# A change to a kernel

A Trainium2 kernel in Tile. Each change is traced through the code before it is run; then its result is given, and at the end why.

## The inputs

From the reference program:

~~~python
D_MODEL = 1024
BATCH = 1
SEQ = 256
DEPTH = 4
GRID_W = 64
CTX_LEN = 256
N_MIXERS = 3
N_A = (DEPTH + 2) // 3
N_B = (DEPTH + 1) // 3
N_C = DEPTH // 3
NORM_EPS = 1e-6
ROPE_BASE = 10000.0
Q_BLOCK = 128
NEG_INF = -1e30
MOD_GAIN = 0.5
A_HEADS = 8
A_Q_RANK = 512
A_KV_RANK = 256
A_NOPE = 128
A_ROPE = 64
A_VDIM = 128
A_WIDTH = A_HEADS * A_VDIM
A_IN = A_Q_RANK + A_KV_RANK + A_ROPE + A_WIDTH
B_HEADS = 16
B_KV_HEADS = 4
B_GROUP = B_HEADS // B_KV_HEADS
B_HDIM = 64
B_WINDOW = 128
B_BLOCK = 128
B_WIDTH = B_HEADS * B_HDIM
B_KVW = B_KV_HEADS * B_HDIM
B_IN = B_WIDTH + 2 * B_KVW + B_WIDTH
C_WIDTH = D_MODEL
C_ORDER = 2
C_SHORT = 3
C_BANDS = 16
C_EMB = 1 + 2 * C_BANDS
C_FFN = 64
C_TARGET = 1e-2
C_FAST = 0.3
C_SLOW = 1.5
C_MIN_DECAY = math.log(C_TARGET) / C_SLOW
C_MAX_DECAY = math.log(C_TARGET) / C_FAST
C_FILTER_GAIN = 0.1
C_IN = (C_ORDER + 1) * C_WIDTH + C_WIDTH
DEPTH_2 = 1
CHUNK = 64
D_POOL = D_MODEL // 2
POOL_WINDOWS = (2, 4, 8, 16)
D_MLSTM = D_MODEL // 2
def setup_inputs(seed=0):
    out = dict(first_inputs(seed))
    for name, value in second_inputs(seed + 1).items():
        if name != "x":
            out[name + "_2"] = value
    return out
def setup_inputs(seed=0):
    import zlib
    import numpy as np
    out = dict(_drawn_inputs(seed))
    spreads = {}
    factors = {'g_pre': 4.435,
     'g_post': 3.992,
     'a_g_q': 8.0,
     'a_g_kv': 3.86,
     'b_sink': 8.0,
     'c_conv_b': 3.661,
     'c_f_freq': 8.0,
     'b_rg_2': 15.549,
     'b_re_2': 41.656,
     'g_head_2': 4.256,
     'pool_scale_2': 3.17}
    for name, (base, spread) in spreads.items():
        noise = np.random.default_rng([zlib.crc32(name.encode()), seed]).standard_normal(out[name].shape)
        drawn = base * np.exp(spread * noise) if base else spread * noise
        out[name] = __import__('jax').numpy.asarray(drawn.astype(out[name].dtype))
    for name, factor in factors.items():
        out[name] = (out[name] * factor).astype(out[name].dtype)
    return out
~~~

## The kernel

This version passes the check below. Parts that the changes do not touch are left out, as marked.

~~~python
import contextlib
import math
from contextlib import ExitStack
import numpy as np
import concourse.bass as bass
import concourse.tile as tile
from concourse import mybir
from concourse._compat import with_exitstack
F32 = mybir.dt.float32
F32R = mybir.dt.float32r
BF16 = mybir.dt.bfloat16
I32 = mybir.dt.int32
# ... lines 13 to 17 left out
P = 128
# ... lines 19 to 21 left out
EPS = 1e-6
# ... lines 23 to 28 left out
_C_OFF = {}
# ... lines 30 to 35 left out
def _constants():
    f32 = np.float32
    c = np.zeros((P, NC_CONST), f32)
    def put(name, a):
        lo, hi = _C_OFF[name]
        a = np.asarray(a, np.float64).reshape(a.shape[0], -1)
        c[:a.shape[0], lo:hi] = a.astype(f32)
# ... lines 43 to 49 left out
    cc = np.concatenate([co, co], -1).reshape(2, P, 64).transpose(1, 0, 2)
    ss = np.concatenate([-si, si], -1).reshape(2, P, 64).transpose(1, 0, 2)
    put("ropec", cc)
    put("ropes", ss)
# ... lines 54 to 60 left out
    put("invcnt", np.broadcast_to(ic.reshape(1, 64), (P, 64)))
    put("iota", np.broadcast_to(np.arange(64.0)[None], (P, 64)))
# ... lines 63 to 91 left out
class _Builder:
    def __init__(self, tc, A, stack):
        self.tc, self.nc, self.A = tc, tc.nc, A
        E = stack.enter_context
        self.pers = E(tc.tile_pool(name="pers", bufs=1))
        self.sm = E(tc.tile_pool(name="sm", bufs=4))
        self.ps = E(tc.tile_pool(name="ps", bufs=1, space=PSUM))
# ... lines 99 to 102 left out
    def open_a(self, stack):
        tc = self.tc
        E = stack.enter_context
        self.big = E(tc.tile_pool(name="big", bufs=28))
        self.rawp = E(tc.tile_pool(name="rawp", bufs=3))
        self.wp = E(tc.tile_pool(name="wp", bufs=10))
        self.tmp = E(tc.tile_pool(name="tmp", bufs=1))
    def acc(self):
        return self.ps.tile([P, 512], F32, tag="acc", bufs=4, name="acc")
    def tp(self):
        return self.ps.tile([P, 512], F32, tag="tp", bufs=2, name="tp")
    def oo(self):
        return self.ps.tile([P, 512], F32, tag="oo", bufs=2, name="oo")
# ... lines 116 to 119 left out
    def small(self, n=8, tag="sm"):
        return self.sm.tile([P, 8], F32, tag=tag, name=tag)[:, 0:n]
# ... lines 122 to 133 left out
    def const(self, name, rows=P):
        lo, hi = _C_OFF[name]
        return self.cst[:rows, lo:hi]
    def setup(self):
# ... lines 138 to 143 left out
        def rowload(dst, b, specs, eng):
            off = 0
            for key, ap in specs:
                n = ap.shape[0]
                eng.dma_start(dst[off:off + n], ap)
                self.col[key] = b * P + off
                off += n
        rowload(first, 2, [("c", flat(A["c"])), ("c_ctx", A["c_ctx"].rearrange("(k p) -> k p", p=P))], nc.sync)
        self.cst = self.pers.tile([P, NC_KEEP], F32, name="cst")
        nc.scalar.dma_start(self.cst, A["k_const"][:, 0:NC_KEEP])
        self.ident = self.const("ident")
        self.cols = self.pers.tile([P, 3, P], F32, name="cols")
        self.colsf = self.cols.rearrange("p a b -> p (a b)")
        self.misc = self.bigrows(1, F32, 1024).at(0)
        self.ropes = self.misc[:, 256:512]
        cond = self.misc[:, 0:256].rearrange("p (k n) -> p k n", k=8)
        pin = self.tc.keep_in_program_order
        pin(nc.gpsimd.dma_start(first[16:112], flat(A["b_mod"])))
        pin(nc.gpsimd.memset(cond, 0.0))
        self.nhalf = self.pers.tile([P, 8], F32, name="nhalf")
        nc.gpsimd.memset(self.nhalf, -0.5)
        self.fb = self.sm.tile([P, 4], F32, tag="fb", bufs=1, name="fb")
        for i, nm in enumerate(("c_f_b1", "c_f_b2", "c_f_freq")):
            pin(nc.gpsimd.dma_start(self.fb[0:64, i:i + 1], A[nm].rearrange("a b -> b a")))
        def turn(b, src):
            n = src.shape[0]
            ps = self.tp()
            nc.tensor.transpose(ps[:, 0:n], src, self.ident[0:n, 0:n])
            nc.vector.tensor_copy(self.cols[:, b, 0:n], ps[:, 0:n])
        self.col["b_mod"] = 2 * P + 16
        turn(2, first)
        c0 = self.col["c"]
        cc = self.colsf[:, c0:c0 + 16]
        th = self.sm.tile([P, 16], F32, tag="cth", bufs=1, name="cth")
        nc.scalar.activation(th, cc, AF.Tanh, scale=0.5)
        nc.vector.tensor_scalar(th, th, 0.5, 0.5, op0=ALU.mult, op1=ALU.add)
# ... lines 180 to 182 left out
        self.junk = self.pers.tile([P, 512], BF16, name="junk")
# ... lines 184 to 187 left out
        def rest():
# ... lines 189 to 200 left out
            self.identr = self.pers.tile([P, P], F32R, name="identr")
            nc.scalar.activation(self.identr, self.ident, AF.Copy)
        return rest
    def late_constants(self):
# ... lines 205 to 211 left out
        self.selr = self.pers.tile([P, 2, P], F32R, name="selr")
# ... lines 213 to 215 left out
        self.identb = self.pers.tile([P, P], BF16, name="identb")
        pin(nc.vector.tensor_copy(self.identb, self.ident))
        self.trib = self.pers.tile([P, 2, P], BF16, name="trib")
        pin(nc.vector.tensor_copy(self.trib[:, 0], c3))
        nc.gpsimd.memset(self.trib[:, 1], 1.0)
        self.gffn8 = self.pers.tile([P, 8], F32, name="gffn8")
        pin(nc.gpsimd.dma_start(self.gffn8, A["g_ffn_2"].rearrange("l (p k) -> p (l k)", p=P)))
        self.sink = self.pers.tile([P, 16], F32, name="sink")
        pin(nc.gpsimd.dma_start(self.sink, A["b_sink"].broadcast_to([P, 16])))
        self.nsink = self.pers.tile([P, 16], F32, name="nsink")
# ... lines 226 to 229 left out
    def split(self, hi, lo, src):
        self.nc.scalar.activation(hi, src, AF.Copy)
        return self.nc.vector.tensor_tensor(lo, src, hi.bitcast(F32), op=ALU.subtract)
    def wchunk(self, apf, kt, n, scales=None):
# ... lines 234 to 236 left out
        for k0 in range(0, kt, kp):
# ... lines 238 to 240 left out
            lo = self.wp.tile([P, 1024], F32R, tag="w4", name="w4")[:, 0:m * n]
            self.due += self.pop
            src = apf(k0, m)
            dst = raw.rearrange("p (k n) -> p k n", k=m)
            if len(src.shape) == 4:
                dst = dst.rearrange("p k (h c) -> p k h c", h=src.shape[2])
                for q in range(m):
                    nc.sync.dma_start(dst[:, q], src[:, q])
            else:
                nc.sync.dma_start(dst, src)
            if scales is None:
                self.split(hi, lo, raw)
            else:
                for q in range(m):
                    sl = slice(q * n, (q + 1) * n)
                    sc = scales(k0 + q)
                    nc.scalar.activation(hi[:, sl], raw[:, sl], AF.Copy, scale=sc)
                    nc.vector.scalar_tensor_tensor(lo[:, sl], raw[:, sl], sc, hi[:, sl].bitcast(F32),
                                                   op0=ALU.mult, op1=ALU.subtract)
            for q in range(m):
                out.append((hi[:, q * n:(q + 1) * n], lo[:, q * n:(q + 1) * n]))
# ... lines 262 to 267 left out
        mm(ps, lh, rh, start=start, stop=False)
        mm(ps, lh, rl, start=False, stop=False)
        mm(ps, ll, rh, start=False, stop=stop)
# ... lines 271 to 289 left out
    def tileF(self, w, act, f, cols, ps, pick=None):
# ... lines 291 to 298 left out
    def projF(self, w, act, c0, c1, nf, evac, split=False):
        cols = [(c0, c1)] if not split else [(c0, (c0 + c1) // 2), ((c0 + c1) // 2, c1)]
        if split:
            accs = [self.acc() for _ in range(nf)]
            for c in cols:
                for f in range(nf):
                    self.tileF(w, act, f, [c], accs[f][:, c[0] - c0:c[1] - c0])
            for f in range(nf):
                evac(f, accs[f])
        else:
            for f in range(nf):
# ... lines 310 to 324 stand in the diff
            "mt": self.sm.tile([P, 2, 2, 8], F32, tag="mt", bufs=2, name="mt"),
            "G": self.sm.tile([P, 2, 8], F32, tag="mG", bufs=2, name="mG"),
        }
        def load(st, ci):
            c0 = ci * 256
            st["raw"] = []
            for kh in range(2):
                raw = (self.bigrows(1, F32, 1024).at(0) if ahead and ci < 8 else
                       self.rawp.tile([P, 1024], F32, tag="rawm", bufs=2, name="rawm"))
                raw = raw.rearrange("p (k n) -> p k n", k=4)
                self.mod_load = nc.sync.dma_start(raw, A["w_mod"][l][kh * 512:(kh + 1) * 512, c0:c0 + 256]
                                  .rearrange("(k p) n -> p k n", p=P))
                st["raw"].append(raw)
            if ci >= 8:
                if ci == 8:
                    m["gb"] = [self.bigrows(1, F32, 1024).at(0) for r in range(2)]
                g = self.t2()
# ... lines 342 to 348 stand in the diff
                for g in range(4):
                    nc.tensor.matmul(ps[32 * g:32 * g + 32], self.cond[:, 4 * kh + g, :], st["raw"][kh][:, g, :],
                                     start=kh == 0, stop=kh == 1)
            if ci < 8:
                st["ev"] = self.t2()[:, 0:256]
                nc.any.tensor_copy(st["ev"], ps)
            else:
                hl = self.t2(F32R)
                st["ev"] = hl[:, 0:256], hl[:, 256:512]
                self.split(*st["ev"], ps)
        def place(st, ci):
            ev = st["ev"]
            if ci < 8:
# ... lines 362 to 364 left out
                kind, k0 = 1 - ci // 4, ci % 4 * 2
                for r in range(2):
                    o = m["mt"][:, kind, r, k0:k0 + 2]
                    nc.vector.tensor_reduce(
                        o, tp.rearrange("p (f g j) -> p f g j", f=2, g=4)[:, :, :, r], axis=AX.X, op=ALU.add)
                    nc.vector.tensor_tensor(o, o, self.colap("b_mod", 24 * l + 2 * ci, 2), op=ALU.add)
                if ci == 7:
                    o = self.col["g_pre"] + 8 * l
                    for r in range(2):
                        nc.vector.scalar_tensor_tensor(m["G"][:, r, :], m["mt"][:, 0, r, :], 1.0,
                                                       self.colsf[:, o:o + 8], op0=ALU.add, op1=ALU.mult)
            else:
                gp, bb = st["g"]
                b = self.oo()
                for r in range(2):
                    br = b[:, r * 256:r * 256 + 256]
                    nc.tensor.matmul(br, self.selr[:, r, :], ev[0], start=True, stop=False)
                    nc.tensor.matmul(br, self.selr[:, r, :], ev[1], start=False, stop=True)
# ... lines 383 to 389 stand in the diff
        m["pre"] = [item(ci) for ci in range(8)]
        m["gate"] = [item(ci) for ci in range(8, 12)]
        return m
    def tr_split(self, src, s, nk, hi, lo, mod=None, k0=0, k1=None):
        nc = self.nc
        c = slice(s * 256, s * 256 + 256)
        for kp in range(k0, k1 or nk, 2):
            ps = self.tp()
            for kk in range(2):
                for t in range(2):
                    nc.tensor.transpose(ps[:, kk * 256 + t * P:kk * 256 + (t + 1) * P],
                                        src[t][:, (kp + kk) * P:(kp + kk + 1) * P], self.ident)
            ps3 = ps.rearrange("p (k n) -> p k n", k=2)
            h, l = hi.pair(kp)[:, :, c], lo.pair(kp)[:, :, c]
            if mod is None:
                self.split(h, l, ps3)
            else:
                G, Sh = mod
                t32 = self.t2()
                t3 = t32.rearrange("p (k n) -> p k n", k=2)
                for kk in range(2):
                    k = kp + kk
                    nc.scalar.activation(t3[:, kk], ps3[:, kk], AF.Identity, scale=G[:, k:k + 1],
                                         bias=0.0 if Sh is None else Sh[:, k:k + 1])
                nc.any.tensor_copy(h, t3)
                nc.vector.tensor_tensor(l, t3, h.bitcast(F32), op=ALU.subtract)
    def prenorm(self, s, G, Sh, hi, lo, col=None):
        nc = self.nc
        ss = self.small(2, "pn_ss")
# ... lines 419 to 425 stand in the diff
                if t:
                    nc.scalar.activation(xn[t][:, sl], self.resid[2 * s + t][:, sl], AF.Copy, scale=r[:, t:t + 1])
                else:
                    nc.vector.tensor_scalar(xn[t][:, sl], self.resid[2 * s + t][:, sl], r[:, t:t + 1], None, op0=ALU.mult)
        self.tr_split(xn, s if col is None else col, 8, hi, lo, (G, Sh))
    def outproj(self, w2, ohl, tiles, m, behind=None):
        nc = self.nc
        self.bg(len(self.q))
        gb = m["gb"]
        act = lambda k: (ohl[k // 4][0].at(k % 4), ohl[k // 4][1].at(k % 4))
        y0 = self.bigrows(4)
# ... lines 437 to 439 left out
                w = self.wcols(w2, 0, 512, 8)
        else:
            w = self.wcols(w2, 0, 512, 8)
        def ev0(t, ps):
            sst[t] = self.small(2, "op_ss")
            self.sumsq(ps, sst[t][:, 0:1])
            nc.vector.tensor_tensor(y0.at(t), ps, gb[1 - t // 2][:, 0:512], op=ALU.mult)
        self.projT(w, act, tiles, ev0)
        w = self.wcols(w2, 512, 512, 8)
        def ev1(t, ps):
            ss = sst[t]
# ... lines 451 to 459 stand in the diff
        self.projT(w, act, tiles, ev1, between=m["next"], serial=len(tiles) == 2)
    def rope(self, dst, src, t, nh):
        nc = self.nc
        c = self.ropes[:, t * 64:t * 64 + 64]
        s = self.ropes[:, P + t * 64:P + t * 64 + 64]
        d3 = dst.rearrange("p (h c) -> p h c", h=nh)
        s3 = src.rearrange("p (h c) -> p h c", h=nh)
        b = self.t2()[:, 0:nh * 64]
        b3 = b.rearrange("p (h c) -> p h c", h=nh)
        nc.vector.tensor_tensor(b3[:, :, 0:32], s3[:, :, 32:64], bc(s[:, 0:32], nh), op=ALU.mult)
        nc.vector.tensor_tensor(b3[:, :, 32:64], s3[:, :, 0:32], bc(s[:, 32:64], nh), op=ALU.mult)
        nc.vector.tensor_tensor(d3, s3, bc(c, nh), op=ALU.mult)
        nc.vector.tensor_tensor(dst, dst, b, op=ALU.add)
    def q_stack(self, src, s, nh, dst):
        nc = self.nc
        qs = []
        for t in range(2):
            a = self.t4(F32R).rearrange("p (h u c) -> p h u c", h=8, u=2)[:, 0:nh]
            s3 = src[t].rearrange("p (h c) -> p h c", h=nh)
# ... lines 479 to 487 left out
    def k_stack(self, src, s, nh, dst):
        nc = self.nc
        ks = []
        for t in range(2):
            a = self.t4(F32R).rearrange("p (h u c) -> p h u c", h=4, u=4)[:, 0:nh]
            s3 = src[t].rearrange("p (h c) -> p h c", h=nh)
            self.split(a[:, :, 0:2, :], a[:, :, 2:4, :], s3.unsqueeze(2).broadcast_to([P, nh, 2, 64]))
# ... lines 495 to 502 left out
    def softmax(self, S, n, scale, head=None):
        nc = self.nc
        mx = self.small(1, "sx_m")
        nc.vector.tensor_reduce(mx, S, axis=AX.X, op=ALU.max)
        nm = self.small(1, "sx_n")
        if head is None:
            nc.vector.tensor_scalar(nm, mx, -scale, None, op0=ALU.mult)
        else:
            nc.vector.tensor_scalar(nm, mx, -scale, self.nsink[:, head:head + 1], op0=ALU.mult, op1=ALU.min)
        p = self.t2()[:, 0:n]
        sm = self.small(1, "sx_s")
        nc.scalar.activation(p, S, AF.Exp, scale=scale, bias=nm, accum_out=sm)
        if head is not None:
            es = self.small(1, "sx_e")
            nc.scalar.activation(es, self.sink[:, head:head + 1], AF.Exp, bias=nm)
            nc.vector.tensor_tensor(sm, sm, es, op=ALU.add)
        r = self.small(1, "sx_r")
# ... lines 520 to 531 left out
    def pT2(self, p2, nk):
# ... lines 533 to 535 left out
        for t in range(2):
# ... lines 537 to 539 left out
            c = slice(t * P, (t + 1) * P)
            self.split(PT[0][:, :, c], PT[1][:, :, c], ps.rearrange("p (k n) -> p k n", k=4)[:, 0:nk])
        return PT
    def gate2(self, dst, ps):
        nc = self.nc
        th = self.t2()[:, 0:ps.free_size()]
        nc.scalar.activation(th, ps, AF.Tanh, scale=0.5)
        nc.vector.scalar_tensor_tensor(dst, th, 1.0, ps, op0=ALU.add, op1=ALU.mult)
    def mla(self, l, j, hh, hl, nxt):
        nc, A = self.nc, self.A
        full = l < 3
        act = lambda k: (hh.at(k), hl.at(k))
        w_in = A["a_w_in"][j]
        tiles = [0, 1, 2, 3] if full else [2, 3]
        q0 = 0 if full else 256
        scale = 192.0 ** -0.5
        streams = (0, 1) if full else (1,)
        cqh, cql = self.bigrows(4, F32R), self.bigrows(4, F32R)
# ... lines 558 to 565 stand in the diff
        def ev_cq(t, ps):
            normed(t, ps, 512, "q")
            if t % 2:
                self.tr_split([xn.pop(("q", t - 1)), xn.pop(("q", t))], t // 2, 4, cqh, cql)
        def project_q():
            w = self.wcols(w_in, 0, 512, 8)
            self.projT(w, act, tiles, ev_cq)
        if full:
            with self.tc.issue_after(self.ahead.ins):
                project_q()
            self.late_constants()
        ckh, ckl = self.bigrows(2, F32R), self.bigrows(2, F32R)
# ... lines 578 to 621 left out
        ws = head_weights(0)
        for hg in range(0, 8, 2):
            wqn, wkv = ws
# ... lines 625 to 633 left out
            if hg < 6:
                ws = head_weights(hg + 2)
            for hx in range(2):
                h = hg + hx
                for s in streams:
# ... lines 639 to 642 left out
                    for t in range(2):
                        S = self.acc()[:, 0:n]
                        tok = slice(s * 256 + t * P, s * 256 + (t + 1) * P)
# ... lines 646 to 649 left out
                        p2.append(self.softmax(S, n, scale))
                    PT = self.pT2(p2, n // P)
                    o = self.oo()[:, 0:256]
                    for k in range(n // P):
                        c = slice(hx * P, (hx + 1) * P)
# ... lines 655 to 658 left out
        for half in range(2):
            oh, ol = self.bigrows(4, F32R), self.bigrows(4, F32R)
            for kp in range(0, 4, 2):
                c = slice(q0, 512)
                self.split(oh.pair(kp)[:, :, c], ol.pair(kp)[:, :, c], gate.pair(half * 4 + kp)[:, :, c])
            ohl.append((oh, ol))
        self.outproj(wo, ohl, tiles, nxt)
    def swa(self, l, hh, hl, m):
# ... lines 667 to 671 left out
        scale = 64.0 ** -0.5
        def project_q(half):
# ... lines 674 to 684 left out
            w = self.wcols(w_in, 512 * half, 512, 8)
# ... lines 686 to 713 left out
        for hp in range(8):
# ... lines 715 to 718 left out
            for s in (0, 1):
                n = 512 if s else 256
                PTs = []
                for hx in range(2):
# ... lines 723 to 725 left out
                    for t in range(2):
                        S = self.acc()[:, 0:n]
                        tok = slice(s * 256 + t * P, s * 256 + (t + 1) * P)
# ... lines 729 to 734 left out
                        p2.append(self.softmax(S, n, scale, h))
# ... lines 736 to 747 left out
        for half in range(2):
            oh, ol = self.bigrows(4, F32R), self.bigrows(4, F32R)
            for kp in range(0, 4, 2):
                self.split(oh.pair(kp), ol.pair(kp), gates[half * 2 + kp // 2].pair(0))
# ... lines 752 to 765 left out
        nc.vector.tensor_scalar(a, ps, b, freq, op0=ALU.add, op1=ALU.mult)
# ... lines 767 to 774 left out
    def filters(self):
# ... lines 776 to 779 left out
        def header():
# ... lines 781 to 797 left out
            nc.vector.tensor_tensor(h2s[64:128], h2, h2s[0:64].bitcast(F32), op=ALU.subtract)
            hd["h2p"] = h2s.rearrange("p (j par) -> p par j", par=2)
        dec = {}
        def part(o, u):
# ... lines 802 to 804 left out
                if d == 0:
                    a = self.bigrows(1, F32, 1024).at(0)
                    sh["w"] = a[0:64, 0:512].rearrange("p (d n) -> p d n", d=2)
                    nc.sync.dma_start(sh["w"], w3[:, :, o * 1024 + c0:o * 1024 + c0 + 256])
                    sh["b"] = a[64:65, 0:256]
                    nc.sync.dma_start(sh["b"], A["c_filt_bias"][0, o:o + 1, c0:c0 + 256])
                    if o == 0:
                        dec[u] = a[:, 512:1024]
                        nc.sync.dma_start(dec[u].rearrange("p (d n) -> p d n", d=2), A["k_dec"][:, :, c0:c0 + 256])
            def load(st, d):
                if d == 0:
                    sh["K"] = self.bigrows(1, F32, 1024).at(0).rearrange("p (a n) -> p a n", a=4)
# ... lines 817 to 823 stand in the diff
                st["w"] = whl
            def rows(st, d):
                ps = self.oo()
                for par in range(2):
                    for q in range(2):
                        nc.tensor.matmul(ps[:, par * 256:par * 256 + 256], hd["h2p"][:, par], st["w"][:, q * 256:q * 256 + 256],
                                         start=q == 0, stop=q == 1)
                t = self.t2()
                nc.vector.tensor_tensor(t, ps, dec[u], op=ALU.mult)
                if d == 0:
                    nc.vector.tensor_tensor(t[0:1, 0:256], t[0:1, 0:256], sh["b"], op=ALU.add)
                a = self.bigrows(1, F32R, 1024).at(0)
                self.split(a[:, 0:512], a[:, 512:1024], t)
                st["h"] = a
            def spec(st, d):
                ps = self.acc()
                a = st["h"]
                for par in range(2):
                    i, q = 2 * d + par, slice(par * 256, par * 256 + 256)
# ... lines 843 to 846 left out
                K = sh["K"]
                nc.vector.tensor_tensor(K[:, 2 * d], e, ps[:, 256:512], op=ALU.add)
                if d == 0:
                    nc.vector.tensor_tensor(K[:, 1], e, ps[:, 256:512], op=ALU.subtract)
                else:
                    nc.vector.tensor_tensor(K[:, 3], ps[:, 256:512], e, op=ALU.subtract)
                    nc.sync.dma_start(self.spec[o, u], K.rearrange("p a n -> p (a n)"))
# ... lines 854 to 858 left out
    def hyena(self, l, hh, hl, m):
# ... lines 860 to 864 left out
        def conv_short(ps, f):
            u = self.t2()
            nc.scalar.activation(u, ps, AF.Identity, scale=cw(1, f), bias=self.colap("conv_b", f))
# ... lines 868 to 883 left out
        def proj(w, j, u, fl, dst, cols=both):
# ... lines 885 to 887 left out
            sl = slice(fl * P, fl * P + P)
# ... lines 889 to 892 left out
        def dft(o, u, z):
            K = S4()
            nc.sync.dma_start(K, self.spec[o, u])
            K = K.rearrange("p (a n) -> p a n", a=4)
            X = []
            for d in range(2):
                sp = []
                for par in range(2):
                    ps = self.acc()
                    q = slice(par * 512, par * 512 + 512)
                    self.mm3(ps, dh[:, 2 * d + par], dl[:, 2 * d + par], z[0][:, q], z[1][:, q], True, True)
                    sp.append(ps)
                x = self.t4()
                e = self.t2()
                nc.scalar.activation(e, sp[0], AF.Copy)
                nc.vector.tensor_tensor(x[:, 0:512], e, sp[1], op=ALU.add)
# ... lines 909 to 927 stand in the diff
                    op = ALU.add if (d == 0) == (par == 0) else ALU.subtract
                    t = self.t2()
                    nc.vector.tensor_tensor(t, Y[:, 0:512], Y[:, 512:1024], op=op)
                    hl_ = S4(F32R)
                    h_, l_ = hl_[:, 0:512], hl_[:, 512:1024]
                    self.last.append(self.split(h_, l_, t))
                    ab.append((h_, l_))
            return ab
        def inv(ab):
            y = [self.oo() for _ in range(2)]
            for d in range(2):
# ... lines 939 to 952 left out
        for f in range(2):
            t = conv_short(accs[f], f)
            sl = slice(f * P, f * P + P)
            self.split(four(z[0])[:, :, sl], four(z[1])[:, :, sl], t)
            self.gate2(gate.at(f), accs[2 + f])
        for u in range(4):
# ... lines 959 to 972 left out
            for par in range(2):
                sl = slice(par * 512, par * 512 + 512)
# ... lines 975 to 990 left out
            for par in range(2):
                sl = slice(par * 512, par * 512 + 512)
# ... lines 993 to 1003 left out
        for half in range(2):
            oh, ol = self.bigrows(4, F32R), self.bigrows(4, F32R)
            for i in range(2):
                self.split(oh.pair(2 * i), ol.pair(2 * i), gates[2 * half + i].pair(0))
            ohl.append((oh, ol))
        self.outproj(A["c_w_out"][0], ohl, [0, 1, 2, 3], m, self.last[-2])
    def hybrid_norm(self, t):
        nc = self.nc
        if t == 0:
            self.hyb = self.bigrows(8, F32R, 256), self.bigrows(8, F32R, 256)
        hh, hl = self.hyb
        G = self.colap("g_mix", 0, 8)
        x = self.resid[2 + t]
# ... lines 1017 to 1025 stand in the diff
            xs = xn[:, k0 * P:k0 * P + 512]
            nc.vector.tensor_scalar(xs, x[:, k0 * P:k0 * P + 512], r, None, op0=ALU.mult)
            ps = self.tp()
            for k in range(4):
                nc.tensor.transpose(ps[:, k * P:(k + 1) * P], xs[:, k * P:(k + 1) * P], self.ident)
            for k in range(4):
                p, g = ps[:, k * P:(k + 1) * P], G[:, k0 + k:k0 + k + 1]
                h = hh.at(k0 + k)[:, c]
                nc.scalar.activation(h, p, AF.Copy, scale=g)
                nc.vector.scalar_tensor_tensor(hl.at(k0 + k)[:, c], p, g, h.bitcast(F32), op0=ALU.mult, op1=ALU.subtract)
    def hybrid(self):
        nc, A = self.nc, self.A
# ... lines 1038 to 1066 left out
        ig = self.bigrows(1, F32, 1024).at(0)[0:4, 0:256]
        nc.scalar.activation(ig, pif[0:4], AF.Identity, bias=bif[0:4])
        fg = self.bigrows(1, F32, 1024).at(0)[0:64, 0:256]
        nc.scalar.activation(fg[32:36], pif[32:36], AF.Identity, bias=bif[32:36])
        f = self.bigrows(1, F32, 1024).at(0)[0:4, 0:256]
        nc.vector.tensor_copy(f, fg[32:36])
        e = self.bigrows(1, F32, 1024).at(0)[0:4, 0:256]
        nc.vector.tensor_scalar(e, f, -1.0, None, op0=ALU.mult)
        nc.vector.tensor_tensor(e, e, f, op=ALU.min)
        nc.scalar.activation(e, e, AF.Exp)
        nc.vector.tensor_scalar(e, e, 1.0, None, op0=ALU.add)
        nc.scalar.activation(e, e, AF.Ln)
# ... lines 1079 to 1085 stand in the diff
        a = padded("scan")
        nc.vector.scalar_tensor_tensor(a[:, 128:384], f, 0.0, e, op0=ALU.min, op1=ALU.subtract)
        F = scan(a, ALU.add)
        nc.vector.tensor_tensor(gf[0:4], ig, F, op=ALU.subtract)
        a = padded("scan")
        nc.vector.tensor_scalar(a[:, 128:384], gf[0:4], 0.0, None, op0=ALU.max)
        F2 = self.bigrows(1, F32, 1024).at(0)[0:4, 0:256]
        nc.vector.tensor_copy(F2, F)
        M = scan(a, ALU.max)
        nM = self.bigrows(1, F32, 1024).at(0)[0:4, 0:256]
        nc.vector.tensor_scalar(nM, M, -1.0, None, op0=ALU.mult)
        nc.vector.tensor_tensor(gf[32:36], F2, M, op=ALU.add)
        th = self.bigrows(8)
        def branch_gate(half, i):
            w = self.wcols(w_in, (2568, 3592)[i] + half * 512, 512, 8)
            self.projT(w, act, T2, lambda t, ps: nc.scalar.activation(th.at(4 * half + 2 * i + t), ps, AF.Tanh, scale=0.5))
        qk = [self.bigrows(4, F32, 256) for _ in range(2)]
        def conv_part(i, c):
            nm = ("conv_q", "conv_k")[i]
            def ev(f, ps):
# ... lines 1106 to 1108 left out
                nc.scalar.activation(y, u, AF.Copy, scale=self.colap(nm, 12 + fi))
# ... lines 1110 to 1127 left out
        nc.gpsimd.dma_start(ghb, A["g_head_2"].broadcast_to([P, 512]))
        so2 = self.bigrows(2)
        so = [so2.at(t) for t in T2]
        def ev_o(t, ps):
            nc.scalar.activation(so[t], ps, AF.Tanh, scale=0.5)
# ... lines 1133 to 1141 left out
        nc.scalar.activation(en, gT[:, :, 32:36], AF.Exp, scale=-1.0)
# ... lines 1143 to 1147 left out
        def weigh(hp):
            ws = pend["w"] = []
            for h in (hp, hp + 1):
                nb = self.tp()[:, 0:256]
                nc.tensor.matmul(nb, self.ident[0:4, h:h + 1].broadcast_to([4, P]), nM, start=True, stop=True)
                S2 = self.acc()
                for si in T2:
# ... lines 1155 to 1165 left out
                    ws.append(wt)
        def attend(hp):
            ws = pend["w"]
            num = [self.oo() for _ in T2]
            for hx in range(2):
                h = hp + hx
                w0, w1 = ws[2 * hx:2 * hx + 2]
                sl = slice(hx * 129, hx * 129 + 129)
# ... lines 1174 to 1176 left out
            for t in T2:
                n3 = num[t][:, 0:258].rearrange("p (h c) -> p h c", h=2)
                d = self.small(2, "ml_d")
                nc.vector.tensor_copy(d, n3[:, :, 128])
                d2 = self.small(2, "ml_d2")
# ... lines 1182 to 1192 left out
        def ev_u(g, ps):
# ... lines 1194 to 1207 left out
            nc.vector.scalar_tensor_tensor(dd, a[:, 16:272], 1.0 / wnd, ps[:, 0:256], op0=ALU.mult, op1=ALU.subtract)
            ic = self.const("invcnt")[:, g * 16:g * 16 + wnd - 1]
            nc.vector.tensor_tensor(dd[:, 0:wnd - 1], a[:, 16:15 + wnd], ic, op=ALU.mult)
            nc.vector.tensor_tensor(dd[:, 0:wnd - 1], dd[:, 0:wnd - 1], ps[:, 0:wnd - 1], op=ALU.subtract)
        def mix_u(g):
# ... lines 1213 to 1215 left out
            nc.scalar.activation(ypr[0].at(g), yp, AF.Copy, scale=sc)
            nc.vector.scalar_tensor_tensor(ypr[1].at(g), yp, sc, ypr[0].at(g).bitcast(F32), op0=ALU.mult, op1=ALU.subtract)
        for i in range(2):
            w = self.wcols(w_in, 256 * i, 256, 8)
            weigh(2 * i)
            self.projF(w, act, 0, 256, 2, lambda f, ps: ev_u(2 * i + f, ps))
            attend(2 * i)
            if i:
                self.more_experts(3)
        branch_gate(1, 1)
        for g in range(4):
            mix_u(g)
        for t in T2:
            mv = self.sm.tile([P, 4, 2], F32, tag="mv", bufs=2, name="mv")
            for h in range(4):
# ... lines 1231 to 1240 stand in the diff
            nc.vector.scalar_tensor_tensor(hm[t], hm[t], 0.5, so[t], op0=ALU.mult, op1=ALU.mult)
        hmr = (self.bigrows(4, F32R, 256), self.bigrows(4, F32R, 256))
        self.tr_split(hm, 0, 4, *hmr)
        self.wr = self.t2()[:, 0:324].rearrange("p (k c) -> p k c", k=9)
        nc.sync.dma_start(self.wr[:, 0:8, 0:4], A["w_rg_2"][0].rearrange("(k p) c -> p k c", p=P))
        nc.sync.dma_start(self.wr[:, 0:8, 4:36], A["w_re_2"][0].rearrange("(k p) c -> p k c", p=P))
        nc.gpsimd.dma_start(self.wr[:, 8, 0:4], A["b_rg_2"].broadcast_to([P, 4]))
        nc.gpsimd.dma_start(self.wr[:, 8, 4:36], A["b_re_2"].broadcast_to([P, 32]))
        nc.gpsimd.tensor_tensor(self.wr[:, 0:8], self.wr[:, 0:8],
                                self.colap("g_ffn", 0, 8).unsqueeze(2).broadcast_to([P, 8, 36]), op=ALU.mult)
        mg = [self.t4() for _ in T2]
        mr = (self.bigrows(8, F32R, 256), self.bigrows(8, F32R, 256))
        for i, (wb, br) in enumerate((("w_br_a_2", ypr), ("w_br_b_2", hmr))):
            for half in range(2):
                sl = slice(half * 512, half * 512 + 512)
                def ev_y(t, ps):
                    g = th.at(4 * half + 2 * i + t)
# ... lines 1258 to 1262 left out
                w = self.wcols(A[wb][0], half * 512, 512, 4)
                self.projT(w, lambda k: (br[0].at(k), br[1].at(k)), T2, ev_y)
                if i:
                    self.tr_split(mg, 0, 8, *mr, k0=4 * half, k1=4 * half + 4)
        self.ss = [self.small(2, "hy_ss") for _ in T2]
        self.hx = [(self.bigrows(1, F32R, 1024).at(0), self.bigrows(1, F32R, 1024).at(0)) for _ in T2]
        h2T = self.bigrows(8, F32, 256)
        self.logits = [self.oo()[:, 0:36] for _ in T2]
        for half in range(2):
            sl = slice(half * 512, half * 512 + 512)
            def ev_m(t, ps):
                a = res[t][:, sl]
                nc.vector.scalar_tensor_tensor(a, ps, 0.5, a, op0=ALU.mult, op1=ALU.add)
                tp = self.tp()
                for k in range(4):
                    nc.tensor.transpose(tp[:, k * P:(k + 1) * P], a[:, k * P:(k + 1) * P], self.ident)
                dst = h2T.tiles[half].rearrange("p (k n) -> p k n", k=4)[:, :, t * P:(t + 1) * P]
                nc.scalar.activation(dst, tp.rearrange("p (k n) -> p k n", k=4), AF.Copy)
                self.sumsq(a, self.ss[t][:, half:half + 1])
# ... lines 1282 to 1288 stand in the diff
            w = self.wcols(A["w_out_2"][0], half * 512, 512, 8)
            self.pop = 1
            self.projT(w, lambda k: (mr[0].at(k), mr[1].at(k)), T2, ev_m)
    def first_max(self, src, oh, eq):
        nc = self.nc
        _, m, n = sh = list(src.shape)
        wide = lambda a: a.unsqueeze(2).broadcast_to(sh)
        mx = self.sm.tile([P, m], F32, tag=f"fm_m{m}", bufs=2, name="fm_m")
        nc.vector.tensor_reduce(mx, src, axis=AX.X, op=ALU.max)
        nc.vector.tensor_tensor(eq, src, wide(mx), op=ALU.is_ge)
        nc.vector.scalar_tensor_tensor(eq, eq, -64.0, bc(self.const("iota")[:, 0:n], m), op0=ALU.mult, op1=ALU.add)
        ix = self.sm.tile([P, m], F32, tag=f"fm_i{m}", bufs=2, name="fm_i")
        nc.vector.tensor_reduce(ix, eq, axis=AX.X, op=ALU.min)
        nc.vector.tensor_tensor(oh, eq, wide(ix), op=ALU.is_equal)
        return mx
    def more_experts(self, n):
        for _ in range(n):
# ... lines 1306 to 1313 left out
            if i < 16:
                src = self.A[("w_e_gate_2", "w_e_up_2")[i // 8]][0, e].rearrange("(p k) n -> p (k n)", p=P)
                c = i % 8 // 2 * 1024
                self.nc.sync.dma_start(a, src[:, c:c + 1024])
            else:
                r = (i - 16) // 2 * P
                self.nc.sync.dma_start(a, self.A["w_e_down_2"][0, e, r:r + P, :])
            self.xw.append(a)
    def moe(self, out):
        nc, A, tc = self.nc, self.A, self.tc
        T2 = [0, 1]
        S4 = lambda dt=F32: self.bigrows(1, dt, 1024).at(0)
        wg_, wu_, wd_ = (A[n][0] for n in ("w_e_gate_2", "w_e_up_2", "w_e_down_2"))
        self.q.clear()
        self.more_experts(36 - len(self.xw))
        one = lambda tag, *sh: self.sm.tile([P, *sh], F32, tag=tag, bufs=1, name=tag)
# ... lines 1330 to 1336 stand in the diff
        el, gl = s88(0), one("gl", 2, 4)
        for t in T2:
            for o, c in ((el[:, 4 * t:4 * t + 4].rearrange("p g e -> p (g e)"), slice(4, 36)), (gl[:, t], slice(0, 4))):
                nc.vector.scalar_tensor_tensor(o, self.logits[t][:, c], r[:, t:t + 1], self.wr[:, 8, c],
                                               op0=ALU.mult, op1=ALU.add)
        hx = self.hx
        gcol = self.gffn8
        W2 = one("W2", 2, 32, 2)
        nc.gpsimd.tensor_copy(W2[:, :, :, 1], r.unsqueeze(2).broadcast_to([P, 2, 32]))
        W = W2[:, :, :, 0]
        self.more_experts(3)
        by = lambda a: a.rearrange("p t (g e) -> p (t g) e", g=4)
        ohg = one("ohg", 2, 4)
        og = ohg.rearrange("p t g -> p (t g)").unsqueeze(2).broadcast_to([P, 8, 8])
# ... lines 1351 to 1357 left out
        ps = self.tp()
# ... lines 1359 to 1375 left out
        def weights():
            eg = one("eg", 2, 4)
            nc.vector.tensor_tensor(eg, gl, gmax.unsqueeze(2).broadcast_to([P, 2, 4]), op=ALU.subtract)
            nc.scalar.activation(eg, eg, AF.Exp)
            nc.vector.tensor_tensor(ex.rearrange("p t g -> p (t g)"), m2, m1, op=ALU.subtract)
            nc.scalar.activation(ex, ex, AF.Exp)
            pg, e2, w1 = one("pg", 2), one("e2", 2), one("w1", 2)
            nc.vector.tensor_reduce(pg, eg, axis=AX.X, op=ALU.add)
            nc.vector.tensor_tensor(ex, ex, ohg, op=ALU.mult)
            nc.vector.tensor_reduce(e2, ex, axis=AX.X, op=ALU.add)
# ... lines 1386 to 1389 left out
            nc.vector.tensor_tensor(u, Am[0], w1.unsqueeze(2).broadcast_to([P, 2, 32]), op=ALU.mult)
            nc.vector.tensor_tensor(W, Am[1], e2.unsqueeze(2).broadcast_to([P, 2, 32]), op=ALU.mult)
            nc.vector.tensor_tensor(W, W, u, op=ALU.add)
        cmax = one("cmax", 1)
        nc.vector.tensor_reduce(cmax, ps[:, 64:96], axis=AX.X, op=ALU.max)
# ... lines 1395 to 1397 left out
        iot = bc(self.const("iota"), 4)
# ... lines 1399 to 1401 left out
        def group(grp):
            es = slice(4 * grp, 4 * grp + 4)
            xg = _Rows([self.t4(), self.t4()], 4, 256)
            for t in T2:
                nc.vector.tensor_tensor(Pm[:, t], iot, pos[:, t, es].unsqueeze(2).broadcast_to([P, 4, 64]),
                                        op=ALU.is_equal)
            for k0 in range(0, 8, 2):
                ps = self.tp().rearrange("p (k n) -> p k n", k=2)
                for k in range(2):
                    c = slice((k0 + k) * P, (k0 + k + 1) * P)
# ... lines 1412 to 1415 left out
                if k0 % 4 == 0:
                    for k in range(2):
                        nc.scalar.activation(xg.at(k0 + k), ps[:, k], AF.Copy, scale=gcol[:, k0 + k:k0 + k + 1])
                else:
                    nc.vector.tensor_tensor(xg.pair(k0), ps, gcol[:, k0:k0 + 2].unsqueeze(2).broadcast_to([P, 2, 256]),
# ... lines 1421 to 1441 left out
        def pair(q):
# ... lines 1443 to 1452 left out
            for u in range(2):
# ... lines 1454 to 1466 left out
                if u == 0:
                    sg = self.t2()
                    nc.scalar.activation(sg, ps, AF.Silu, scale=sw[:, i, 1:2])
# ... lines 1470 to 1477 left out
            def down():
# ... lines 1479 to 1485 left out
                for hf in range(2):
                    yh, yl = self.t2(F32R), self.t2(F32R)
                    nc.scalar.activation(yh, dn[hf], AF.Copy, scale=sw[:, i, 0:1])
                    nc.vector.scalar_tensor_tensor(yl, dn[hf], sw[:, i, 0:1], yh.bitcast(F32),
                                                   op0=ALU.mult, op1=ALU.subtract)
# ... lines 1491 to 1514 left out
            self.more_experts(24)
        for f in live:
            f()
        gw = S4()
        nc.gpsimd.dma_start(gw, A["g_final_2"].rearrange("(a n) -> a n", a=1).broadcast_to([P, 1024]))
        def final(x):
            ys = [self.t4() for _ in T2]
            ss = [self.small(2, "pn_ss") for _ in T2]
            sl = [slice(hf * 512, hf * 512 + 512) for hf in range(2)]
            for hf in range(2):
                for t in T2:
# ... lines 1526 to 1534 stand in the diff
        final(yacc)
        res = [S4() for _ in T2]
        for t in T2:
            for hf in range(2):
                nc.any.tensor_copy(res[t][:, hf * 512:hf * 512 + 512], yacc[t][hf])
        rv = nc.values_load(flag[0:1, 0:1], min_val=0, max_val=1)
        with tc.If(rv > 0):
            h2T = self.bigrows(8, F32, 256)
            for t in T2:
                a = self.t4()
                nc.vector.tensor_tensor(a, hx[t][0].bitcast(F32), hx[t][1].bitcast(F32), op=ALU.add)
# ... lines 1546 to 1553 left out
            with tc.For_i(0, 32, 1) as e:
                wc = self.sm.tile([P, 2], F32, tag="wc", bufs=2, name="wc")
                nc.sync.dma_start(wc, wov_d[:, :, bass.ds(e, 1)].rearrange("p t o -> p (t o)"))
                ld = lambda src, k0, n: src[bass.ds(e, 1), k0 * P:(k0 + n) * P, :].rearrange("o (k p) n -> p (o k) n", p=P)
                ld8 = lambda src, k0: src[bass.ds(e, 1)].rearrange("o (p k) n -> p (o k) n", p=P)[:, k0:k0 + 2]
                g, u, d = [], [], []
                for i in range(4):
                    for lst, src in ((g, wg_), (u, wu_)):
                        s = S4().rearrange("p (k n) -> p k n", k=2)
                        nc.sync.dma_start(s, ld8(src, 2 * i))
# ... lines 1564 to 1657 left out
def bc(ap, n):
    return ap.unsqueeze(1).broadcast_to([ap.shape[0], n, ap.shape[1]])
# ... lines 1660 to 1672 left out
def kernel(**inputs):
# ... lines 1674 to 1677 left out
    for name, a in [(n, inputs[n]) for n in _INS] + list(_constants().items()):
# ... lines 1679 to 1681 left out
        args.append(nc.dram_tensor(f"in_{name}_dram", a.shape, mybir.dt.from_np(a.dtype), kind="ExternalInput").ap())
    outs = []
    for i, (shape, dtype) in enumerate(_OUTS):
        dt = mybir.dt.from_np(np.dtype(dtype))
        outs.append(nc.dram_tensor(f"out_{i}_dram", shape, dt, kind="ExternalOutput").ap())
# ... lines 1687 to 1690 left out
~~~

## The check

Each version is built for the chip and then run in the instruction-level simulator with its race detector on. The run must end, and the outputs must be finite and agree with the reference within bounds. A version can fail by a data race, a semaphore race, a deadlock, NaN or inf, wrong values, a read of memory that it has not written, or a refusal by the build. The simulator fills memory that was never written with NaN and refuses most reads of bytes that still belong to an earlier tile. Tile gives a tile its slot at its first write; tiles of one tag take their slots in the order in which the code first writes them, while other ready work may be reordered; a deadlock over slots is found when the kernel is built.

## Change 1, to the kernel above

~~~diff
--- before.py
+++ after.py
@@ -310,15 +310,19 @@
                 ps = self.acc()
                 self.tileF(w, act, f, cols, ps)
                 evac(f, ps)
-    def rstd(self, ss, n, m):
+    def rstd(self, ms, m, plus=None):
         nc = self.nc
         v = self.small(m, "rs_v")
-        nc.gpsimd.tensor_scalar(v, ss, 1.0 / n, EPS, op0=ALU.mult, op1=ALU.add)
+        if plus is None:
+            nc.vector.tensor_scalar(v, ms, EPS, None, op0=ALU.add)
+        else:
+            nc.vector.scalar_tensor_tensor(v, ms, EPS, plus, op0=ALU.add, op1=ALU.add)
         r = self.small(m, "rs_r")
         nc.gpsimd.tensor_tensor(r, v, self.nhalf[:, 0:m], op=ALU.pow)
         return r
-    def sumsq(self, src, ss, out=None):
-        self.nc.scalar.activation(self.junk[:, 0:src.free_size()] if out is None else out, src, AF.Square, accum_out=ss)
+    def sumsq(self, src, ss, out=None, n=1024):
+        self.nc.scalar.activation(self.junk[:, 0:src.free_size()] if out is None else out, src, AF.Square,
+                                  scale=n ** -0.5, accum_out=ss)
     def mods(self, l, ahead=False):
         nc, A = self.nc, self.A
         m = {
@@ -342,7 +346,7 @@
                 st["g"] = g[:, 0:256], g[:, 256:512]
                 nc.gpsimd.dma_start(g[:, 0:256], A["g_post"][l:l + 1, c0 - 2048:c0 - 1792].broadcast_to([P, 256]))
                 nc.gpsimd.dma_start(g[:, 256:512], A["b_mod"][l:l + 1, c0:c0 + 256].broadcast_to([P, 256]))
-                nc.gpsimd.tensor_tensor(g[:, 256:512], g[:, 256:512], g[:, 0:256], op=ALU.mult)
+                nc.vector.tensor_tensor(g[:, 256:512], g[:, 256:512], g[:, 0:256], op=ALU.mult)
         def multiply(st, ci):
             ps = self.oo()[:, 0:256]
             for kh in range(2):
@@ -383,7 +387,7 @@
                 for r in range(2):
                     g = m["gb"][r][:, ci * 256 - 2048:ci * 256 - 1792]
                     nc.vector.tensor_tensor(g, b[:, r * 256:r * 256 + 256], gp, op=ALU.mult)
-                    nc.gpsimd.tensor_tensor(g, g, bb, op=ALU.add)
+                    nc.vector.tensor_tensor(g, g, bb, op=ALU.add)
         def item(ci):
             st = {}
             return [lambda: load(st, ci), lambda: multiply(st, ci), lambda: place(st, ci)]
@@ -419,7 +423,7 @@
         xn = [self.t4() for _ in range(2)]
         for t in range(2):
             self.sumsq(self.resid[2 * s + t], ss[:, t:t + 1], xn[t])
-        r = self.rstd(ss, 1024, 2)
+        r = self.rstd(ss, 2)
         for i in range(4):
             sl = slice(i * 256, (i + 1) * 256)
             for t in range(2):
@@ -451,9 +455,7 @@
             self.sumsq(ps, ss[:, 1:2])
             y1 = self.t2()
             nc.vector.tensor_tensor(y1, ps, gb[1 - t // 2][:, 512:1024], op=ALU.mult)
-            s1 = self.small(1, "op_s1")
-            nc.gpsimd.tensor_tensor(s1, ss[:, 0:1], ss[:, 1:2], op=ALU.add)
-            r = self.rstd(s1, 1024, 1)
+            r = self.rstd(ss[:, 0:1], 1, ss[:, 1:2])
             for y, sl in ((y0.at(t), slice(0, 512)), (y1, slice(512, 1024))):
                 x = self.resid[t][:, sl]
                 nc.vector.scalar_tensor_tensor(x, y, r, x, op0=ALU.mult, op1=ALU.add)
@@ -558,8 +560,8 @@
         xn = {}
         def normed(t, ps, n, key):
             ss = self.small(1, "cn_ss")
-            self.sumsq(ps, ss)
-            r = self.rstd(ss, n, 1)
+            self.sumsq(ps, ss, n=n)
+            r = self.rstd(ss, 1)
             a = self.t2()[:, 0:n]
             nc.vector.tensor_scalar(a, ps, r, None, op0=ALU.mult)
             xn[key, t] = a
@@ -817,7 +819,7 @@
                 w = sh["w"]
                 ws = self.t2()
                 for q in range(2):
-                    nc.gpsimd.tensor_tensor(ws[64 * q:64 * q + 64, 0:256], w[:, 0], w[:, 1],
+                    nc.vector.tensor_tensor(ws[64 * q:64 * q + 64, 0:256], w[:, 0], w[:, 1],
                                             op=ALU.add if d == 0 else ALU.subtract)
                 whl = self.t2(F32R)
                 self.split(whl[:, 0:256], whl[:, 256:512], ws[:, 0:256])
@@ -909,19 +911,17 @@
                 a, b = (e, sp[1]) if d == 0 else (sp[1], e)
                 nc.vector.tensor_tensor(x[:, 512:1024], a, b, op=ALU.subtract)
                 X.append(x)
-            def prod(eng, out, x, kind):
-                for q in range(2):
-                    h = slice(q * 512, (q + 1) * 512)
-                    eng.tensor_tensor(out[:, h].rearrange("p (s n) -> p s n", s=2),
-                                      x[:, h].rearrange("p (s n) -> p s n", s=2),
-                                      bc(K[:, kind * 2 + q], 2), op=ALU.mult)
+            def prod(out, x, kind):
+                v = lambda a: a.rearrange("p (q s n) -> p q s n", q=2, s=2)
+                nc.vector.tensor_tensor(v(out), v(x), K[:, kind * 2:kind * 2 + 2].unsqueeze(2).broadcast_to([P, 2, 2, 256]),
+                                        op=ALU.mult)
             Ys, Y2 = S4(), S4()
-            prod(nc.gpsimd, Ys, X[0], 1)
-            prod(nc.vector, Y2, X[1], 1)
-            prod(nc.vector, X[0], X[0], 0)
+            prod(Y2, X[1], 1)
+            prod(Ys, X[0], 1)
+            prod(X[0], X[0], 0)
             nc.vector.tensor_tensor(Y2, X[0], Y2, op=ALU.subtract)
-            prod(nc.gpsimd, X[1], X[1], 0)
-            nc.gpsimd.tensor_tensor(Ys, Ys, X[1], op=ALU.add)
+            prod(X[1], X[1], 0)
+            nc.vector.tensor_tensor(Ys, Ys, X[1], op=ALU.add)
             ab = []
             for d, Y in ((0, Y2), (1, Ys)):
                 for par in range(2):
@@ -1017,9 +1017,7 @@
         ss = self.small(2, "pn_ss")
         for hf in range(2):
             self.sumsq(x[:, hf * 512:hf * 512 + 512], ss[:, hf:hf + 1])
-        s1 = self.small(1, "op_s1")
-        nc.gpsimd.tensor_tensor(s1, ss[:, 0:1], ss[:, 1:2], op=ALU.add)
-        r = self.rstd(s1, 1024, 1)
+        r = self.rstd(ss[:, 0:1], 1, ss[:, 1:2])
         xn = self.t4()
         c = slice(t * P, t * P + P)
         for k0 in range(0, 8, 4):
@@ -1079,7 +1077,7 @@
         def scan(a, op):
             for d in (1, 2, 4, 8, 16, 32, 64, 128):
                 b = padded("scan")
-                (nc.gpsimd if op == ALU.add else nc.vector).tensor_tensor(
+                nc.vector.tensor_tensor(
                     b[:, 128:384], a[:, 128:384], a[:, 128 - d:384 - d], op=op)
                 a = b
             return a[:, 128:384]
@@ -1231,10 +1229,7 @@
                 st = self.small(6, "bn")
                 nc.vector.bn_stats(st, hm[t][:, h * P:(h + 1) * P])
                 nc.vector.bn_aggr(mv[:, h], st)
-            v = self.small(4, "ln_v")
-            nc.vector.tensor_scalar(v, mv[:, :, 1], EPS, None, op0=ALU.add)
-            r = self.small(4, "ln_r")
-            nc.gpsimd.tensor_tensor(r, v, self.nhalf[:, 0:4], op=ALU.pow)
+            r = self.rstd(mv[:, :, 1], 4)
             for h in range(4):
                 x = hm[t][:, h * P:(h + 1) * P]
                 nc.vector.tensor_scalar(x, x, mv[:, h, 0:1], r[:, h:h + 1], op0=ALU.subtract, op1=ALU.mult)
@@ -1282,7 +1277,7 @@
                 h, lo = (by_eight(self.hx[t][i])[:, 64 * half:64 * half + 64] for i in range(2))
                 a8 = a.rearrange("p (q k) -> p q k", k=8)
                 nc.scalar.activation(h, a8, AF.Copy)
-                (nc.gpsimd if half and t else nc.vector).tensor_tensor(lo, a8, h.bitcast(F32), op=ALU.subtract)
+                nc.vector.tensor_tensor(lo, a8, h.bitcast(F32), op=ALU.subtract)
                 for k in range(4 * half, 4 * half + 4):
                     nc.tensor.matmul(self.logits[t], h2T.at(k)[:, t * P:(t + 1) * P], self.wr[:, k],
                                      start=k == 0, stop=k == 7)
@@ -1330,7 +1325,7 @@
         r2 = one("r2", 2)
         for t in T2:
             nc.vector.tensor_tensor(r2[:, t:t + 1], self.ss[t][:, 0:1], self.ss[t][:, 1:2], op=ALU.add)
-        r = self.rstd(r2, 1024, 2)
+        r = self.rstd(r2, 2)
         scratch = self.t2()
         s64 = lambda i: scratch[:, 64 * i:64 * i + 64]
         s88 = lambda i: s64(i).rearrange("p (g e) -> p g e", g=8)
@@ -1526,9 +1521,7 @@
                     self.sumsq(x[t][hf], ss[t][:, hf:hf + 1])
                     nc.vector.tensor_tensor(ys[t][:, sl[hf]], x[t][hf], gw[:, sl[hf]], op=ALU.mult)
             for t in T2:
-                s1 = self.small(1, "op_s1")
-                nc.gpsimd.tensor_tensor(s1, ss[t][:, 0:1], ss[t][:, 1:2], op=ALU.add)
-                r = self.rstd(s1, 1024, 1)
+                r = self.rstd(ss[t][:, 0:1], 1, ss[t][:, 1:2])
                 nc.scalar.activation(ys[t][:, sl[0]], ys[t][:, sl[0]], AF.Copy, scale=r)
                 nc.vector.tensor_scalar(ys[t][:, sl[1]], ys[t][:, sl[1]], r, None, op0=ALU.mult)
                 nc.sync.dma_start(out[0, t * P:(t + 1) * P, :], ys[t])
~~~

### Trace

1. Diff in order.
 - `rstd`: takes a mean `ms` and optional `plus`. The add of EPS moves from Pool to Vector (tags `rs_v`, `rs_r`).
 - `sumsq`: gains `scale=n ** -0.5`.
 - `mods.load`: `g` product on Vector. `place`: `g + bb` on Vector.
 - `prenorm`, `outproj`, `normed`, `hybrid_norm`, `moe`, `final`: new `rstd` calls. Tag `op_s1` goes in three of them.
 - `filters.load`: half-height `ws` sum on Vector.
 - `dft`: `prod` becomes one [P,2,2,256] op, all on Vector, and `Y2` is written before `Ys`.
 - `scan`: always Vector.
 - Head norm: `rstd(mv[:, :, 1], 4)`, tags `ln_v` and `ln_r` go.
 - `ev_m`: `lo` subtraction always on Vector.

2. Arithmetic of the norm. Before: sum(x²)/n + EPS. The Trainium skill's ScalarE page gives `func(scale * in + bias)` with the accumulator summing results along the free dim. With n=1024 the scale is 1/32, Square gives x²/1024, and the accumulator holds the mean share. n=512 gives 0.0442 squared = 1/512, up to rounding. `v = ms + EPS` then equals the former value. Two halves: each `ss` column holds sum/1024 over 512 elements, and (s0 + EPS) + s1 is the full mean plus EPS. No double EPS arises.

3. Does every pair match in n? `prenorm` sums 1024 elements with the default. `outproj` sums two halves of 512 with the default 1024, then `rstd(ss[:, 0:1], 1, ss[:, 1:2])`. `normed` passes `n=n` and calls without `plus`. `hybrid_norm` and `final` have two halves with the default. In `ev_m`, `self.sumsq(a, self.ss[t][:, half:half + 1])` uses 1024 for each half, and `moe` adds the two into `r2` before `rstd(r2, 2)`. The head norm uses `bn_aggr` variance, already a mean, and adds EPS only; it never passes through `sumsq`. No printed site is left with the old division or a missing one.

4. The output of Square is also written: `junk` is discarded. In `prenorm` it goes to `xn[t]`, which is overwritten for all four 256-wide slices by `self.resid * r` before `tr_split` reads it. The scaled square therefore never leaks.

5. Shapes and slots of `rstd`. `mv[:, :, 1]` is [P,4] with step 2; `v` is [P,4] and `nhalf[:, 0:4]` is [P,4], memset over eight columns. The `sm` pool gives each of these tags 4 slots. Head norm at t=0 writes one `rs_v` and one `rs_r`; t=1 the same. Each is consumed by the four `tensor_scalar` ops right below, so two live at most. `moe`'s `r` is followed by two in each call of `final`, a count the diff leaves alone. No slot wait forms a ring there.

6. `scalar_tensor_tensor(v, ms, EPS, plus, add, add)`: in0 and in1 are SBUF [P,1] columns of one `ss` tile, both starting at partition 0. The skill's Vector hang rule needs inputs in different quadrants, which these are not. The writers of both columns are the two `sumsq` accumulators: in `outproj`, `ev0` writes column 0 and `ev1` column 1, before the call. Tile orders ScalarE to Vector, and then Vector to the Pool `pow`, through the tracked accesses.

7. `mods`: `g[:, 256:512]` and `g[:, 0:256]` are filled by two Pool DMAs and then multiplied. Vector now waits on those DMAs through tracked tile accesses. In `place`, `g` comes from `nc.vector.tensor_tensor(g, b..., gp)`, then `g + bb`, all SBUF. The former cross-engine dependency becomes a same-engine one on Vector, which the skill says still needs a wait; tracked read-after-write on tile accesses supplies it. Can the earlier Vector op block a slot? The two DMAs are the first writes of `g` and still claim it, so the claim order of that tag stays put.

8. `filters.load`: inputs `w[:, 0]`, `w[:, 1]` sit at partitions 0..63; output for q=0 is 0..63, for q=1 64..127. Is a partition-shifted output fine on Vector? The kernel's `h2s[64:128]` write has in1 at `h2s[0:64]` with the same instruction on Vector. Both inputs here start in quadrant 0, so no hang pairing.

9. `dft.prod` indices. Old, q=0: out 0..511 seen as s=2, n=256, times `K[:, kind*2]`. q=1: 512..1023 times `K[:, kind*2+1]`. New: element q*512+s*256+n takes K row kind*2+q, since `K[:, kind*2:kind*2+2]` is [P,2,256], unsqueezed to [P,2,1,256] and broadcast over s. First element (0,0,0), middle (1,0,0)=512, last (1,1,255)=1023 agree. The K strides are 256, 0, 1: three free dims that cannot merge.

10. Are three free dims legal? The skill's DVE notes describe the layout as three 3-D patterns. `k_stack` also runs `split` with a [P,nh,2,64] source broadcast over u into `a[:, :, 2:4, :]`, whose Vector subtraction has strides 64, 0, 1 and 256, 64, 1. The operand form fits.

11. Order in `dft`. Y2 = X1·K[2:4], Ys = X0·K[2:4]; X0 = X0·K[0:2] in place after Ys took the old X0; Y2 = X0 − Y2; X1 = X1·K[0:2] after Y2 took the old X1; Ys += X1. The same values as before. In-place uses identical patterns. Could swapping the claims of `Ys` and `Y2` strand a slot? Both are claimed before either can be released under either order, and `prod(Ys, X[0], 1)` needs only X[0] and K, ready already. The swap makes nothing wait on something behind it.

12. `scan`: d=1 reads 127..382 of `a`, d=128 reads 0..255; writes 128..383 of another `b`. The padding code is left out, but its allocation calls keep their order. The max scan already ran these shapes on Vector. Add in fp32 on Vector carries the same sums. `ev_m`: `lo` of `self.hx` is SBUF, `a8` is SBUF, and Vector already did three of four cases.

13. Forecast. The riskiest new access is the four-dimensional broadcast product in `dft`, closed by the index check and by the same operand rank in `k_stack`. Next is the scaled `sumsq` contract, which every printed call meets. The move of work from Pool to Vector removes no hand-written wait. Remaining doubt is slot pressure from the changed schedule; nothing printed shows a cycle. The version should pass.

Verdict before the run: it passes the check (chance of passing: 88 in 100).

### Result

The version passed the check. It also gave the right result on a Trainium2 chip.

## Why change 1 passed

A near version was refused by the build:

~~~text
AssertionError: tensor_scalar on nc.gpsimd: op0=add and op1=pow must each be one of bypass, add, subtract, mult, max, min, is_equal, is_gt, is_ge, is_le, is_lt, the Pool engine's TENSOR_SCALAR op set (neuron-cc: NCC_IXCG966 "Instruction engine check failed (Pool)"; a bit-vector op pair is a Vector-engine-only form there, NCC_IBIR766). not_equal and the bit-vector ops run on nc.vector.tensor_scalar; divide, pow, mod and abs_max on neither engine's tensor_scalar
  line 1610, in run: prenorms(m, [0])
  line 1609, in prenorms: self.prenorm(s, m["G"][:, 1 - s, :], m["mt"][:, 1, 1 - s, :], *h)
  line 418, in prenorm: r = self.rstd(ss, 2)
[cut]
~~~

From that version to this one (the hunks that bear on the fault; 3 others are left out):

~~~diff
--- before.py
+++ after.py
@@ -161,4 +161,6 @@
         pin(nc.gpsimd.dma_start(first[16:112], flat(A["b_mod"])))
         pin(nc.gpsimd.memset(cond, 0.0))
+        self.nhalf = self.pers.tile([P, 8], F32, name="nhalf")
+        nc.gpsimd.memset(self.nhalf, -0.5)
         self.fb = self.sm.tile([P, 4], F32, tag="fb", bufs=1, name="fb")
         for i, nm in enumerate(("c_f_b1", "c_f_b2", "c_f_freq")):
@@ -309,7 +311,13 @@
                 self.tileF(w, act, f, cols, ps)
                 evac(f, ps)
-    def rstd(self, ms, m):
+    def rstd(self, ms, m, plus=None):
+        nc = self.nc
+        v = self.small(m, "rs_v")
+        if plus is None:
+            nc.vector.tensor_scalar(v, ms, EPS, None, op0=ALU.add)
+        else:
+            nc.vector.scalar_tensor_tensor(v, ms, EPS, plus, op0=ALU.add, op1=ALU.add)
         r = self.small(m, "rs_r")
-        self.nc.gpsimd.tensor_scalar(r, ms, EPS, -0.5, op0=ALU.add, op1=ALU.pow)
+        nc.gpsimd.tensor_tensor(r, v, self.nhalf[:, 0:m], op=ALU.pow)
         return r
     def sumsq(self, src, ss, out=None, n=1024):
~~~

The place most easily broken is `rstd`, which nearly every norm uses. The near version folded it into one Pool instruction, `self.nc.gpsimd.tensor_scalar(r, ms, EPS, -0.5, op0=ALU.add, op1=ALU.pow)`. The build refused it at the first `prenorm`. The rule comes from the message: Pool's tensor_scalar takes no `pow`, and it adds that `pow` runs on neither engine's tensor_scalar.

This version keeps the power as `nc.gpsimd.tensor_tensor(r, v, self.nhalf[:, 0:m], op=ALU.pow)`, the form that the kernel before the change already used. The exponent is a tensor, `nhalf`, [P, 8], set by `nc.gpsimd.memset(self.nhalf, -0.5)`. The largest `m` is 4, so the slice stays inside it. The EPS add moved to Vector, with `add` alone in both branches.

The values hold as well. `scale=n ** -0.5` inside Square turns the accumulated sum into a share of the mean. Paired halves are added in `(ms + EPS) + plus`, so EPS enters once. The second most exposed place, `prod` in `dft`, maps element q*512 + s*256 + n to K row kind*2 + q, as the two former instructions did.

The trace in hindsight. The forecast was right. Steps 2, 3 and 5 carry it: scale, matching n and the operands of `rstd`. Step 5 checks shapes and the memset but never asks whether `pow` is allowed on Pool in that form, which is what the near version failed on.

Step 1 holds: "Tag `op_s1` goes in three of them" is right for `outproj`, `hybrid_norm` and `final`. Step 10 quotes "three 3-D patterns", yet the Trainium skill names that for `s3s3d3_tt`; it fits the rank of three free dims. Step 12 is right that `lo` ran on Vector in three of four cases, but rests on left-out lines for `padded`.

Step 5 is loose in one point: the four `tensor_scalar` ops of the head norm read only the `rs_r` tile, while the `rs_v` tile is read by the `pow` alone; its slot conclusion stands. Step 13 leaves slot pressure open; the pass settles it for the build.

To carry over. When scalar arithmetic is fused or moved between Pool and Vector, check each ALU operation against the set that instruction form allows on that engine; `pow` as a Pool tensor_tensor built here, while `pow` in a Pool tensor_scalar was refused.
